# Bias rows of the log matmul moved to a bf16 high/low split, two state operations moved to GpSimd, and the steady-loop sums and reciprocal reordered

A Trainium2 kernel in Tile, reviewed for correctness before it was run.

## The reference

~~~python
import numpy as np
def setup_inputs():
    batch, seq_len, d_model = (16, 2048, 256)
    return {'w': np.random.randn(d_model).astype(np.float32) * 0.1, 'u': np.random.randn(d_model).astype(np.float32), 'k': np.random.randn(batch, seq_len, d_model).astype(np.float32), 'v': np.random.randn(batch, seq_len, d_model).astype(np.float32)}
def reference(w: np.ndarray, u: np.ndarray, k: np.ndarray, v: np.ndarray) -> np.ndarray:
    batch, seq_len, d_model = k.shape
    output = np.zeros_like(v)
    for b in range(batch):
        aa = np.zeros(d_model, dtype=np.float32)
        bb = np.zeros(d_model, dtype=np.float32)
        pp = np.full(d_model, -1e+38, dtype=np.float32)
        for t in range(seq_len):
            kk = k[b, t, :].copy()
            vv = v[b, t, :].copy()
            ww = u + kk
            qq = np.maximum(pp, ww)
            e1 = np.exp(pp - qq)
            e2 = np.exp(ww - qq)
            output[b, t, :] = (e1 * aa + e2 * vv) / (e1 * bb + e2 + 1e-08)
            ww = pp - w + kk
            qq = np.maximum(ww, kk)
            e1 = np.exp(ww - qq)
            e2 = np.exp(kk - qq)
            aa = e1 * aa + e2 * vv
            bb = e1 * bb + e2
            pp = qq
    return output.astype(np.float32)
import numpy as _np_drawn
_drawn = setup_inputs
def setup_inputs():
    _np_drawn.random.seed(64133007)
    return _drawn()
~~~

## The kernel before

This version passed the check below.

~~~python
from contextlib import ExitStack
import concourse.bass as bass
import concourse.tile as tile
from concourse import bass_utils, mybir
from concourse._compat import with_exitstack
F32 = mybir.dt.float32
F32R = mybir.dt.float32r
BF16 = mybir.dt.bfloat16
ALU = mybir.AluOpType
ACT = mybir.ActivationFunctionType
@with_exitstack
def kernel_body(
    ctx: ExitStack,
    tc: tile.TileContext,
    w: bass.AP,
    u: bass.AP,
    k: bass.AP,
    v: bass.AP,
    out: bass.AP,
):
    nc = tc.nc
    K = tc.keep_in_program_order
    PE, DVE, SC, POOL, SP = nc.tensor, nc.vector, nc.scalar, nc.gpsimd, nc.sync
    B, T, Dm = k.shape
    HS = 64
    TC = 2 * HS
    NST = T // TC
    D = 2 * Dm
    NP = 4 * NST
    RING = 12
    AHEAD = 6
    LAG = 10
    RS = 2.0 ** -20
    CAP = 54.0
    ON_DVE = (0, 1, NST - 1)
    consts = ctx.enter_context(tc.tile_pool(name="consts", bufs=1))
    kpool = ctx.enter_context(tc.tile_pool(name="kpool", bufs=AHEAD))
    vpool = ctx.enter_context(tc.tile_pool(name="vpool", bufs=5))
    vbpool = ctx.enter_context(tc.tile_pool(name="vbpool", bufs=4))
    rpool = ctx.enter_context(tc.tile_pool(name="rpool", bufs=6))
    small = ctx.enter_context(tc.tile_pool(name="small", bufs=2))
    tiny = ctx.enter_context(tc.tile_pool(name="tiny", bufs=1))
    ps = ctx.enter_context(tc.tile_pool(name="ps", bufs=1, space=bass.MemoryType.PSUM))
    kr_of, vr_of, VB = {}, {}, {}
    def v_mode(n):
        return "dma" if n >= LAG and n % 4 == 3 else "dve"
    def rows_of(x, n):
        c, p = divmod(n, 4)
        return x[4 * p:4 * p + 4, c * TC:(c + 1) * TC, :].rearrange("n t d -> t n d")
    def load_k(n, queue=SP):
        kr_of[n] = kpool.tile([128, 4, Dm], F32, tag="kr", name="kr")
        K(queue.dma_start(out=kr_of[n], in_=rows_of(k, n)))
    def load_v(n, queue=SP):
        if v_mode(n) == "dma":
            VB[n] = vbpool.tile([128, 4, Dm], BF16, tag="vb", name="vb")
            K(POOL.dma_start(out=VB[n], in_=rows_of(v, n)))
        else:
            vr_of[n] = vpool.tile([128, 4, Dm], F32, tag="vr", name="vr")
            K(queue.dma_start(out=vr_of[n], in_=rows_of(v, n)))
    def load(n):
        for x, f in ((n - 1, load_v), (n, load_k)) if n < LAG + AHEAD else ((n, load_k), (n, load_v)):
            if x < NP and (f == load_k or v_mode(x) != "dma"):
                f(x)
    def matrix(name, dt):
        return consts.tile([128, 128], dt, tag=name, name=name)
    def fill(ap, value):
        K(DVE.memset(ap.bitcast(F32) if ap.dtype == F32R else ap, value))
    GE, NE = ALU.is_ge, ALU.not_equal
    def select(ap, cmp, fill, base, cm, pattern):
        K(POOL.affine_select(out=ap, in_=ap, pattern=pattern, compare_op=cmp,
                             fill=fill, base=base, channel_multiplier=cm))
    M1, I1, Lx, COf = [matrix(x, F32) for x in ("M1", "I1", "Lx", "COf")]
    wuf = consts.tile([128, 2, Dm], F32, tag="wuf", name="wuf")
    CB_of = [consts.tile([128, 4, 128], BF16, tag=f"CB{j}", name=f"CB{j}") for j in range(2)]
    idle = CB_of[1].rearrange("p b x -> p (b x)")
    OH = consts.tile([128, 56], BF16, tag="OH", name="OH")
    Sel = consts.tile([128, 3, 2, 2, 4, 2], F32, tag="Sel", name="Sel")
    def load_row(eng, r, g0, x):
        K(eng.dma_start(out=wuf.rearrange("(g r) n d -> r g n d", r=32)[r, g0:4], in_=bass.AP(
            tensor=x.tensor, offset=x.offset, ap=[[0, 4 - g0], [0, 2], list(x.ap[0])])))
    K(POOL.memset(wuf[:, 0], 0.0))
    fill(wuf[:, 1], 0.0)
    fill(idle, 0.0)
    fill(M1, -1.0)
    fill(I1, 0.0)
    load_k(0)
    load_row(SC, 0, 0, w)
    load_row(SC, 1, 2, u)
    for n in range(1, AHEAD):
        load_k(n)
        load_v(n - 1)
    K(SC.preload_act_table_set("natural_log_exp_and_others"))
    for q in range(2):
        K(POOL.iota(COf[64 * q:64 * q + 64, :], pattern=[[0, 2], [1, HS]], base=-HS // 2 - q, channel_multiplier=0,
                    allow_small_or_imprecise_dtypes=True))
    select(M1, GE, 0.0, -1, -1, [[1, 128]])
    select(I1, NE, 1.0, 0, -1, [[1, 128]])
    for g in (2, 3):
        select(COf, NE, 1.0, -32 * g - 1, 1, [[0, 128]])
    NLE, NLZ, CO = matrix("NLE", F32R), matrix("NLZ", F32R), matrix("CO", F32R)
    K(DVE.tensor_scalar(NLE, M1, 0.5, None, ALU.add))
    for h in range(2):
        fill(NLE[HS * h:HS * h + HS, HS * (1 - h):HS * (2 - h)], 0.0)
    K(DVE.tensor_tensor(NLZ, NLE, I1, ALU.add))
    K(DVE.tensor_copy(CO, COf))
    fill(Lx, 1.0)
    fill(Sel, 0.0)
    fill(OH, 0.0)
    for h in range(2):
        fill(OH[HS * h:HS * h + HS, 24 + h:25 + h], 1.0)
        fill(OH[HS * h:HS * h + 1, 32 + h:33 + h], 1.0)
    for j, r in ((0, 0), (1, 8), (2, 64)):
        for h in range(2):
            select(Sel[:, j, h], NE, 1.0, -r - h, 1, [[-16, 2], [-2, 4], [-32, 2]])
    select(Lx, GE, 0.0, -1, -1, [[1, 128]])
    for h in range(2):
        select(Lx, NE, 1.0, -(HS * h + HS - 1), 1, [[0, 128]])
    WU = consts.tile([128, D], F32R, tag="WU", name="WU")
    mats = {"OH": OH, "Sel": Sel.rearrange("p a h n c i -> p (a h) n (c i)")}
    def out_matrices(*names):
        if "L" in names:
            for h in range(2):
                fill(Lx[HS * h:HS * h + HS, HS * (1 - h):HS * (2 - h)], 0.0)
        for name in names:
            x, f = I1 if name[0] == "I" else Lx, RS if name[-1] == "N" else 1.0
            mats[name] = matrix(name, BF16)
            K(DVE.tensor_single_scalar(mats[name], x, f, op=ALU.mult))
    EZR = consts.tile([128, 4, RING, 2, D], BF16, tag="EZR", name="EZR")
    KM = {}
    PS = ps.tile([128, 8, D], F32, tag="PS", name="PS")
    DENB, NUMB, MISC = PS[:, 4:6, :], PS[:, 6, :], PS[:, 7, :]
    TURNS = LAG
    def half(n, z):
        j = (2 * n + z) % 3 if n < TURNS else z
        return PS[:, 2 * j:2 * j + 2, :]
    def ez(n):
        return EZR[:, :, n % RING]
    def round_k(n):
        km = consts.tile([128, 4, Dm], F32R, tag=f"km{n % 2}", name="km") if n < 2 else KM[n - 2]
        K(DVE.tensor_copy(km, kr_of.pop(n)))
        KM[n] = km
    def logs(n):
        km = KM[n].rearrange("p (i n) d -> p i (n d)", i=2)
        def rows(q):
            for i in range(2):
                g = 32 * (2 * q + i)
                K(PE.matmul(half(n, q)[:, i, :], CO[g:g + 32, :], WU[g:g + 32, :], start=True, stop=False,
                            tile_position=(g, 0), skip_group_check=True))
        def steps(q):
            for i in range(2):
                K(PE.matmul(half(n, q)[:, i, :], (NLE, NLZ)[q], km[:, i, :], start=False, stop=True,
                            skip_group_check=True))
        rows(0)
        rows(1)
        steps(0)
        steps(1)
    def exps(n):
        if n < TURNS:
            for q in range(2):
                K(SC.activation(ez(n)[:, q], half(n, q), ACT.Exp))
        else:
            K(SC.activation(ez(n)[:, 0:2], PS[:, 0:4, :].rearrange("p (q i) x -> p q i x", q=2), ACT.Exp))
    def cast_v(n):
        mode = v_mode(n)
        if mode == "dma":
            return
        vb = vbpool.tile([128, 4, Dm], BF16, tag="vb", name="vb")
        vr = vr_of.pop(n)
        if mode == "act":
            K(SC.activation(vb, vr, ACT.Copy))
        elif mode == "pool":
            K(POOL.tensor_copy(vb, vr))
        else:
            K(DVE.tensor_copy(vb, vr))
        VB[n] = vb
    def times_v(n):
        vb = VB.pop(n).rearrange("p (i n) d -> p i (n d)", i=2)
        K(DVE.tensor_mul(ez(n)[:, 2:4], ez(n)[:, 0:2], vb.unsqueeze(1).broadcast_to([128, 2, 2, D])))
    st = {}
    A_of = [consts.tile([128, 6, 32], F32, tag=f"A{j}", name=f"A{j}") for j in range(2)]
    LL_of = [consts.tile([128, 2, 32, 3], F32, tag=f"LL{j}", name=f"LL{j}") for j in range(2)]
    F_of, P_of = [[consts.tile([128, 32, 3], F32, tag=f"{x}{j}", name=f"{x}{j}") for j in range(2)] for x in "FP"]
    AB_of = [consts.tile([128, 2, 2, 32], F32, tag=f"AB{j}", name=f"AB{j}") for j in range(2)]
    def state_start():
        fill(CB_of[0], 0.0)
        K(DVE.memset(LL_of[0][:, 0, :, 0:1], -100.0))
        K(DVE.memset(LL_of[1][:, 1, :, 2:3], 0.0))
        for F in F_of:
            K(DVE.memset(F[:, :, 0:1], -1.0e30))
        K(DVE.memset(AB_of[0][:, :, 0, :], 0.0))
    def sums(n):
        c, p = divmod(n, 4)
        t = MISC[:, 0:Dm]
        for o in range(2):
            x = 24 - 16 * o - 2 * p
            for j in range(4):
                q, i = divmod(j, 2)
                K(PE.matmul(t[32 * j:32 * j + 32, :], mats["OH"][:, x:x + 32],
                            ez(n)[:, 2 * q, i, Dm * o:Dm * o + Dm],
                            start=p == 0 and o == 0, stop=p == 3 and o == 1,
                            tile_position=(0, 32 * j), skip_group_check=True))
    def copy_sums(c):
        ts = tiny.tile([128, Dm], F32, tag="ts", name="ts")
        if c == NST - 1:
            K(DVE.tensor_copy(ts, MISC[:, 0:Dm]))
        else:
            K(SC.activation(ts, MISC[:, 0:Dm], ACT.Copy))
        st[c, "ts"] = ts
    def turn(c):
        TS = MISC[:, Dm:Dm + 192].rearrange("p (a n e m) -> p a n e m", a=6, n=2, e=2)
        ts = st.pop((c, "ts"))
        for e in range(2):
            K(PE.matmul(TS[:, :, :, e, :], ts[:, 128 * e:128 * e + 128], mats["Sel"], start=True, stop=True,
                        skip_group_check=True))
        st[c, "TS"] = TS.rearrange("p a n e m -> p a (n e m)")
    def state_logs(c):
        K(SC.activation(LL_of[c % 2][:, :, :, 1:3].rearrange("p a m h -> p a h m"),
                        st[c, "TS"][:, 0:4, :].rearrange("p (a h) x -> p a h x", a=2), ACT.Ln))
    def state_frames(c):
        E = DVE if c in ON_DVE else POOL
        LL, F = LL_of[c % 2], F_of[c % 2]
        for h, x in enumerate((LL_of[(c + 1) % 2][:, 1, :, 2:3], LL[:, 1, :, 1:2])):
            K(E.tensor_tensor(F[:, :, 1 + h:2 + h], x, LL[:, 1, :, 1 + h:2 + h], ALU.add))
    def state_scan(c):
        flat = [x.rearrange("p m s -> p (m s)") for x in (P_of[c % 2], F_of[c % 2], LL_of[c % 2][:, 0])]
        K(DVE.tensor_tensor_scan(*flat, 0.0, ALU.add, ALU.max))
    def state_offsets(c):
        E = DVE if c in ON_DVE else POOL
        A, P, F = [x[c % 2] for x in (A_of, P_of, F_of)]
        out = A.rearrange("p h m -> p m h")
        Q = tiny.tile([128, 32, 2], F32, tag="Q", name="Q")
        K(E.tensor_tensor(Q, P[:, :, 0:2], F[:, :, 1:3], ALU.add))
        K(E.tensor_tensor(out[:, :, 0:2], Q, P[:, :, 1:3], ALU.subtract))
        K(E.tensor_single_scalar(out[:, :, 2:4], Q, CAP, op=ALU.min))
        K(E.tensor_single_scalar(out[:, :, 4:6], P[:, :, 1:3], -1.0, op=ALU.mult))
        K(E.tensor_copy(LL_of[(c + 1) % 2][:, 0, :, 0:1], P[:, :, 2:3]))
    def state_weights(c):
        G = tiny.tile([128, 6, 32], F32, tag="G", name="G")
        K(SC.activation(G, A_of[c % 2], ACT.Exp))
        st[c, "G"] = G
    def state_chain(c):
        G, TS = st[c, "G"], st.pop((c, "TS"))
        AB = AB_of[c % 2]
        tb = tiny.tile([128, 2, 2, 32], F32, tag="tb", name="tb")
        if c:
            x = tiny.tile([128, 2, 32], F32, tag="x", name="x")
            K(DVE.tensor_mul(x, AB[:, :, 0, :], G[:, 0, :].unsqueeze(1).broadcast_to([128, 2, 32])))
        K(DVE.tensor_mul(tb, TS.rearrange("p (a h) x -> p a h x", a=3)[:, 0:3:2],
                         G[:, 4:6, :].unsqueeze(1).broadcast_to([128, 2, 2, 32])))
        K(DVE.tensor_add(AB[:, :, 1, :], x, tb[:, :, 0, :]) if c else DVE.tensor_copy(AB[:, :, 1, :], tb[:, :, 0, :]))
        CB = CB_of[c % 2]
        K(DVE.tensor_mul(bass.AP(tensor=CB.tensor, offset=CB.offset, ap=[list(CB.ap[0]), [64, 2], [32, 2], [129, 4], [4, 8]]),
                         AB.rearrange("p a h (b m) -> p a h b m", b=4),
                         G[:, 2:4, :].rearrange("p h (b m) -> p h b m", b=4).unsqueeze(1).broadcast_to([128, 2, 2, 4, 8])))
        st[c, "tb"] = tb
    def state_next(c):
        G, tb = st.pop((c, "G")), st.pop((c, "tb"))
        AB, nxt = AB_of[c % 2], AB_of[(c + 1) % 2]
        y = tiny.tile([128, 2, 32], F32, tag="y", name="y")
        K(POOL.tensor_mul(y, AB[:, :, 1, :], G[:, 1, :].unsqueeze(1).broadcast_to([128, 2, 32])))
        K(POOL.tensor_add(nxt[:, :, 0, :], y, tb[:, :, 1, :]))
        if 4 * c + 11 < NP:
            load_v(4 * c + 11)
    def turn_back(c):
        t = MISC[:, Dm:Dm + 128]
        for b in range(4):
            K(PE.matmul(t, CB_of[c % 2][:, b, :], mats["Id"], start=b == 0 and c == NST - 1, stop=b == 3,
                        skip_group_check=True))
        st[c, "CT"] = t
    def inject(c):
        cb = small.tile([128, 128], BF16, tag="cb", name="cb")
        K(DVE.tensor_copy(cb, st.pop((c, "CT"))))
        r0 = 4 * c % RING
        for q in range(2):
            for h in range(2):
                r, x = HS * h + HS - 1, 32 * (2 * q + h)
                K(POOL.dma_start(
                    out=EZR[r:r + 1, 2 * q, r0:r0 + 4, :, :].rearrange("o p i (b x) -> o (p i b) x", b=4),
                    in_=cb[x:x + 32, :]))
    RD = {}
    def den(n):
        for m, q in (("L", 0), ("Id", 1)):
            for i in range(2):
                K(PE.matmul(DENB[:, i, :], mats[m], ez(n)[:, q, i, :], start=q == 0, stop=q == 1,
                            skip_group_check=True))
    def recip(n, between=lambda: None):
        rd = rpool.tile([128, 2, D], F32, tag="rd", name="rd")
        for i in (slice(0, 1), slice(1, 2)) if n == NP - 1 else (slice(0, 2),):
            K(SC.activation(rd[:, i, :], DENB[:, i, :], ACT.Ln, scale=RS))
            between()
            K(SC.activation(rd[:, i, :], rd[:, i, :], ACT.Exp, scale=-1.0))
        RD[n] = rd
    def num(n, bank, i):
        for m, q in (("LN", 2), ("IdN", 3)):
            K(PE.matmul(bank, mats[m], ez(n)[:, q, i, :], start=q == 2, stop=q == 3, skip_group_check=True))
    def mult(n, bank, i):
        rd = RD[n]
        K(DVE.tensor_mul(rd[:, i, :], bank, rd[:, i, :]))
    def store(n):
        K(SP.dma_start(out=rows_of(out, n), in_=RD.pop(n).rearrange("p i (n d) -> p (i n) d", n=2)))
    def last_outputs(n, H):
        c, p = divmod(n, 4)
        for i in range(2):
            mult(n, H[:, i, :], i)
            for j, eng in ((0, SP), (1, SC)):
                b = 4 * p + 2 * i + j
                K(eng.dma_start(out=out[b, c * TC:(c + 1) * TC, :], in_=RD[n][:, i, Dm * j:Dm * j + Dm]))
    later = {}
    for c in range(NST):
        s = 4 * c + 3
        plan = [(s + 1, "act" if s + 1 < LAG else "recip", copy_sums), (s + 1, "pe", turn),
                (s + 2, "act", state_logs), (s + 2, "mid", state_frames), (s + 2, "scan", state_scan), (s + 2, "scan", state_offsets),
                (s + 3, "recip", state_weights), (s + 3, "chain", state_chain),
                (s + 4, "nums", turn_back), (s + 4, "mid", inject), (s + 4, "mid", state_next)]
        if c == 0:
            plan = [(s + 1, "act", copy_sums), (s + 1, "pe", turn), (s + 2, "act", state_logs),
                    (s + 2, "chain", state_frames), (s + 2, "chain", state_scan), (s + 2, "chain", state_offsets),
                    (s + 3, "act", state_weights), (s + 3, "chain", state_chain),
                    (s + 4, "logs", turn_back), (s + 4, "logs", inject), (s + 4, "round", state_next)]
        if c == 1:
            plan = [(s + 1, "act", copy_sums), (s + 1, "pe", turn), (s + 2, "act", state_logs),
                    (s + 2, "chain", state_frames), (s + 2, "chain", state_scan), (s + 2, "chain", state_offsets)] + plan[6:]
        if c == NST - 1:
            plan = [(s + 1, "copy", copy_sums), (s + 1, "turn", turn),
                    (s + 1, "post", state_logs), (s + 1, "mid", state_frames), (s + 1, "mid", state_scan), (s + 1, "mid", state_offsets),
                    (s + 2, "post", state_weights), (s + 2, "first", state_chain),
                    (s + 3, "turn", turn_back), (s + 3, "first", inject)]
        for slot, where, f in plan:
            later.setdefault((slot, where), []).append((f, c))
    def small_work(n, where):
        for f, c in later.pop((n, where), []):
            f(c)
    def idle_matmuls(n, bank):
        for _ in range(n):
            K(PE.matmul(bank, idle[:, 0:128], idle, start=True, stop=True, skip_group_check=True))
    idle_matmuls(10, MISC)
    round_k(0)
    K(SC.activation(WU, wuf.rearrange("p n d -> p (n d)"), ACT.Copy))
    logs(0)
    round_k(1)
    cast_v(0)
    for n in range(LAG):
        load(n + AHEAD)
        exps(n)
        if n % 4 == 0 and n:
            sums(n - 1)
        small_work(n, "act")
        small_work(n, "logs")
        logs(n + 1)
        if n % 4:
            sums(n - 1)
        small_work(n, "pe")
        idle_matmuls(2, NUMB)
        times_v(n)
        small_work(n, "chain")
        round_k(n + 2)
        small_work(n, "round")
        cast_v(n + 1)
        if n < 4:
            (state_start, lambda: out_matrices("L"), lambda: out_matrices("IdN", "LN"),
             lambda: out_matrices("Id"))[n]()
    for n in range(LAG, NP):
        q, qp = n - LAG, n - LAG - 1
        load(n + AHEAD)
        if qp >= 0:
            num(qp, NUMB, 0)
        den(q)
        small_work(n, "nums")
        if n % 2 == 0:
            sums(n - 1)
        exps(n)
        small_work(n, "act")
        recip(q, lambda: small_work(n, "recip"))
        if qp >= 0:
            mult(qp, NUMB, 0)
        small_work(n, "mid")
        if n + 2 < NP:
            round_k(n + 2)
        if n + 1 < NP:
            cast_v(n + 1)
        else:
            times_v(n)
        if qp >= 0:
            num(qp, NUMB, 1)
            mult(qp, NUMB, 1)
        small_work(n, "scan")
        if qp >= 0:
            store(qp)
        if n + 1 < NP:
            times_v(n)
            small_work(n, "chain")
            logs(n + 1)
        else:
            den(q + 1)
        if n % 2:
            sums(n - 1)
        small_work(n, "pe")
    sums(NP - 1)
    small_work(NP, "copy")
    late = []
    for n in range(NP, NP + LAG + 1):
        q, qp = n - LAG, n - LAG - 1
        H = PS[:, 2 * (n % 2):2 * (n % 2) + 2, :]
        for i in range(2):
            num(qp, H[:, i, :], i)
        small_work(n, "turn")
        if q < NP:
            recip(q, lambda: small_work(n, "recip"))
        small_work(n, "post")
        if q + 1 < NP:
            den(q + 1)
        small_work(n, "first")
        if qp == NP - 1:
            last_outputs(qp, H)
            break
        late.append((qp, H))
        if n != NP + 1:
            for x, bank in late:
                mult(x, bank, slice(0, 2))
                store(x)
            late = []
        small_work(n, "mid")
    assert not later
_INS = ['w', 'u', 'k', 'v']
_OUTS = [((16, 2048, 256), 'float32')]
def kernel(**inputs):
    import numpy as _np
    import concourse.bacc as _bacc
    import concourse.tile as _tile
    from concourse import mybir as _mybir
    from concourse.bass_utils import run_bass_kernel_spmd as _run
    nc = _bacc.Bacc("TRN2", target_bir_lowering=False, num_devices=1)
    arrays, args = {}, []
    for name in _INS:
        a = _np.ascontiguousarray(inputs[name])
        if a.dtype.kind in "iu":
            a = a.astype(_np.int64)
        arrays[f"in_{name}_dram"] = a
        args.append(nc.dram_tensor(f"in_{name}_dram", a.shape, _mybir.dt.from_np(a.dtype), kind="ExternalInput").ap())
    for i, (shape, dtype) in enumerate(_OUTS):
        dt = _mybir.dt.from_np(_np.dtype(dtype))
        args.append(nc.dram_tensor(f"out_{i}_dram", shape, dt, kind="ExternalOutput").ap())
    with _tile.TileContext(nc) as tc:
        kernel_body(tc, *args)
    r = _run(nc, [arrays], core_ids=[0])
    got = tuple(r.results[0][f"out_{i}_dram"] for i in range(len(_OUTS)))
    return got[0]
~~~

## The change

The decay and bonus rows that seed each log matmul become bf16 instead of float32r. Each 32-partition group now holds a rounded high part and, 16 partitions further on, the remainder, so one cheap bf16 matmul keeps nearly full precision, and one 256-wide row is broadcast over the two batches. `u` is loaded from the SP queue, and two small operations of `state_offsets` run on GpSimd for the first chunks. In the steady loop `sums(n - 1)` and `recip` move between the second `num` and its `mult`, to fill the engines more evenly.

~~~diff
--- before.py
+++ after.py
@@ -69,54 +69,60 @@
     def select(ap, cmp, fill, base, cm, pattern):
         K(POOL.affine_select(out=ap, in_=ap, pattern=pattern, compare_op=cmp,
                              fill=fill, base=base, channel_multiplier=cm))
     M1, I1, Lx, COf = [matrix(x, F32) for x in ("M1", "I1", "Lx", "COf")]
-    wuf = consts.tile([128, 2, Dm], F32, tag="wuf", name="wuf")
+    wuf = consts.tile([128, Dm], F32, tag="wuf", name="wuf")
+    WUH = consts.tile([128, Dm], BF16, tag="WUH", name="WUH")
+    Rest4 = consts.tile([128, 4, 2], F32, tag="Rest4", name="Rest4")
+    Rest = consts.tile([128, 1], F32, tag="Rest", name="Rest")
     CB_of = [consts.tile([128, 4, 128], BF16, tag=f"CB{j}", name=f"CB{j}") for j in range(2)]
     idle = CB_of[1].rearrange("p b x -> p (b x)")
     OH = consts.tile([128, 56], BF16, tag="OH", name="OH")
     Sel = consts.tile([128, 3, 2, 2, 4, 2], F32, tag="Sel", name="Sel")
     def load_row(eng, r, g0, x):
-        K(eng.dma_start(out=wuf.rearrange("(g r) n d -> r g n d", r=32)[r, g0:4], in_=bass.AP(
-            tensor=x.tensor, offset=x.offset, ap=[[0, 4 - g0], [0, 2], list(x.ap[0])])))
-    K(POOL.memset(wuf[:, 0], 0.0))
-    fill(wuf[:, 1], 0.0)
+        K(eng.dma_start(out=wuf.rearrange("(j r) d -> r j d", r=16)[r, 2 * g0:8], in_=bass.AP(
+            tensor=x.tensor, offset=x.offset, ap=[[0, 8 - 2 * g0], list(x.ap[0])])))
+    K(POOL.memset(wuf, 0.0))
     fill(idle, 0.0)
     fill(M1, -1.0)
     fill(I1, 0.0)
     load_k(0)
     load_row(SC, 0, 0, w)
-    load_row(SC, 1, 2, u)
-    for n in range(1, AHEAD):
+    load_k(1)
+    load_row(SP, 1, 2, u)
+    load_v(0)
+    for n in range(2, AHEAD):
         load_k(n)
         load_v(n - 1)
     K(SC.preload_act_table_set("natural_log_exp_and_others"))
     for q in range(2):
         K(POOL.iota(COf[64 * q:64 * q + 64, :], pattern=[[0, 2], [1, HS]], base=-HS // 2 - q, channel_multiplier=0,
                     allow_small_or_imprecise_dtypes=True))
     select(M1, GE, 0.0, -1, -1, [[1, 128]])
     select(I1, NE, 1.0, 0, -1, [[1, 128]])
-    for g in (2, 3):
-        select(COf, NE, 1.0, -32 * g - 1, 1, [[0, 128]])
-    NLE, NLZ, CO = matrix("NLE", F32R), matrix("NLZ", F32R), matrix("CO", F32R)
+    for x in (65, 81, 97, 113):
+        select(COf, NE, 1.0, -x, 1, [[0, 128]])
+    NLE, NLZ, CO = matrix("NLE", F32R), matrix("NLZ", F32R), matrix("CO", BF16)
     K(DVE.tensor_scalar(NLE, M1, 0.5, None, ALU.add))
     for h in range(2):
         fill(NLE[HS * h:HS * h + HS, HS * (1 - h):HS * (2 - h)], 0.0)
     K(DVE.tensor_tensor(NLZ, NLE, I1, ALU.add))
     K(DVE.tensor_copy(CO, COf))
+    fill(Rest4, 0.0)
     fill(Lx, 1.0)
     fill(Sel, 0.0)
     fill(OH, 0.0)
     for h in range(2):
         fill(OH[HS * h:HS * h + HS, 24 + h:25 + h], 1.0)
         fill(OH[HS * h:HS * h + 1, 32 + h:33 + h], 1.0)
+    select(Rest4, NE, -1.0, -16, 1, [[-32, 4], [-1, 2]])
     for j, r in ((0, 0), (1, 8), (2, 64)):
         for h in range(2):
             select(Sel[:, j, h], NE, 1.0, -r - h, 1, [[-16, 2], [-2, 4], [-32, 2]])
     select(Lx, GE, 0.0, -1, -1, [[1, 128]])
     for h in range(2):
         select(Lx, NE, 1.0, -(HS * h + HS - 1), 1, [[0, 128]])
-    WU = consts.tile([128, D], F32R, tag="WU", name="WU")
+    WU = consts.tile([128, Dm], BF16, tag="WU", name="WU")
     mats = {"OH": OH, "Sel": Sel.rearrange("p a h n c i -> p (a h) n (c i)")}
     def out_matrices(*names):
         if "L" in names:
             for h in range(2):
@@ -143,9 +149,10 @@
         km = KM[n].rearrange("p (i n) d -> p i (n d)", i=2)
         def rows(q):
             for i in range(2):
                 g = 32 * (2 * q + i)
-                K(PE.matmul(half(n, q)[:, i, :], CO[g:g + 32, :], WU[g:g + 32, :], start=True, stop=False,
+                K(PE.matmul(half(n, q)[:, i, :], CO[g:g + 32, :],
+                            WU[g:g + 32, :].unsqueeze(1).broadcast_to([32, 2, Dm]), start=True, stop=False,
                             tile_position=(g, 0), skip_group_check=True))
         def steps(q):
             for i in range(2):
                 K(PE.matmul(half(n, q)[:, i, :], (NLE, NLZ)[q], km[:, i, :], start=False, stop=True,
@@ -225,16 +232,17 @@
         flat = [x.rearrange("p m s -> p (m s)") for x in (P_of[c % 2], F_of[c % 2], LL_of[c % 2][:, 0])]
         K(DVE.tensor_tensor_scan(*flat, 0.0, ALU.add, ALU.max))
     def state_offsets(c):
         E = DVE if c in ON_DVE else POOL
+        E2 = POOL if c < NST - 1 else DVE
         A, P, F = [x[c % 2] for x in (A_of, P_of, F_of)]
         out = A.rearrange("p h m -> p m h")
         Q = tiny.tile([128, 32, 2], F32, tag="Q", name="Q")
         K(E.tensor_tensor(Q, P[:, :, 0:2], F[:, :, 1:3], ALU.add))
         K(E.tensor_tensor(out[:, :, 0:2], Q, P[:, :, 1:3], ALU.subtract))
         K(E.tensor_single_scalar(out[:, :, 2:4], Q, CAP, op=ALU.min))
-        K(E.tensor_single_scalar(out[:, :, 4:6], P[:, :, 1:3], -1.0, op=ALU.mult))
-        K(E.tensor_copy(LL_of[(c + 1) % 2][:, 0, :, 0:1], P[:, :, 2:3]))
+        K(E2.tensor_single_scalar(out[:, :, 4:6], P[:, :, 1:3], -1.0, op=ALU.mult))
+        K(E2.tensor_copy(LL_of[(c + 1) % 2][:, 0, :, 0:1], P[:, :, 2:3]))
     def state_weights(c):
         G = tiny.tile([128, 6, 32], F32, tag="G", name="G")
         K(SC.activation(G, A_of[c % 2], ACT.Exp))
         st[c, "G"] = G
@@ -333,10 +341,12 @@
     def idle_matmuls(n, bank):
         for _ in range(n):
             K(PE.matmul(bank, idle[:, 0:128], idle, start=True, stop=True, skip_group_check=True))
     idle_matmuls(10, MISC)
+    K(DVE.tensor_reduce(Rest, Rest4.rearrange("p g j -> p (g j)"), mybir.AxisListType.X, ALU.add))
     round_k(0)
-    K(SC.activation(WU, wuf.rearrange("p n d -> p (n d)"), ACT.Copy))
+    K(SC.activation(WUH, wuf, ACT.Copy))
+    K(DVE.scalar_tensor_tensor(WU, WUH, Rest, wuf, ALU.mult, ALU.add))
     logs(0)
     round_k(1)
     cast_v(0)
     for n in range(LAG):
@@ -365,13 +375,10 @@
         if qp >= 0:
             num(qp, NUMB, 0)
         den(q)
         small_work(n, "nums")
-        if n % 2 == 0:
-            sums(n - 1)
         exps(n)
         small_work(n, "act")
-        recip(q, lambda: small_work(n, "recip"))
         if qp >= 0:
             mult(qp, NUMB, 0)
         small_work(n, "mid")
         if n + 2 < NP:
@@ -381,8 +388,11 @@
         else:
             times_v(n)
         if qp >= 0:
             num(qp, NUMB, 1)
+        sums(n - 1)
+        recip(q, lambda: small_work(n, "recip"))
+        if qp >= 0:
             mult(qp, NUMB, 1)
         small_work(n, "scan")
         if qp >= 0:
             store(qp)
@@ -391,10 +401,8 @@
             small_work(n, "chain")
             logs(n + 1)
         else:
             den(q + 1)
-        if n % 2:
-            sums(n - 1)
         small_work(n, "pe")
     sums(NP - 1)
     small_work(NP, "copy")
     late = []
~~~

## The check

The check is the build for the chip, then a run in the instruction-level simulator with its race detector on. The run must end, and the outputs must be finite and agree with the reference within bounds. The ways it can end:

A. it passes
B. a data race: two accesses to the same memory (SBUF, PSUM or DRAM) that nothing orders, a PSUM bank conflict among them
C. a semaphore race: a wait that different increments can meet, or an increment or clear that is not ordered with a wait and can change what the wait sees
D. deadlock or hang: instructions wait on each other for ever, whether the build finds the cycle, the simulator stops, or the run times out
E. NaN or inf turns up in an output or on the way
F. wrong values: finite, but they differ from the reference by more than the check allows
G. a read of memory that was never written or still holds another tile's data, or an access out of bounds
H. the build refuses the kernel: no space, an operand or instruction that the hardware rules do not allow, or a check of the builder such as low-precision accumulation
I. the chip stops the program with an error

## The review, before the run

**Split rows.** `"(j r) d -> r j d", r=16` puts `w` on partitions 0, 16, …, 112. `[r, 2 * g0:8]` with `g0=2` puts `u` on 65, 81, 97 and 113. The source APs are [8, 256] and [4, 256], which match. `memset(wuf, 0.0)` covers every other partition.

`Rest4` is -1 where p = 16 + 32g + j, with g in 0..3 and j in 0..1. `Rest` is therefore -1 on 16, 17, 48, 49, 80, 81, 112 and 113, and 0 elsewhere. `WUH*Rest + wuf` gives the rounded value on 0, 32, 64, 96, 65 and 97, and the remainder on 16, 48, 80, 112, 81 and 113. Partitions 17 and 49 stay zero.

`COf` holds the same ramp on all partitions of each half, so the remainder rows meet the right coefficients. The ones sit on 65, 81, 97 and 113, matching `u`. The integers -33..31 are exact in bf16. The residual is about 2^-18 of `w`, times 33: near 4e-5 in the exponent, below the bf16 rounding of `EZR`.

**Order of the set-up.** `Rest4` goes DVE fill, Pool select, DVE reduce. `wuf` goes Pool memset, two DMAs, ScalarE copy, DVE combine. All are tile accesses that Tile tracks. The two DMAs are now on different queues but write disjoint partitions.

**MISC bank (bank 7), least trust in scheduling.** `turn_back` runs with `start=False` except for the last chunk. It needs the written bits of columns 256:384 clear. As the Trainium skill's PSUM page says, a starting matmul clears bits over the whole bank in the quadrants it writes.
- `turn(c)` at n=4c+4, "pe", sets the bits.
- `sums(4c+4)` has p=0, o=0 and starts in all four quadrants. It runs at n=4c+5, now mid-trip, and clears them.
- `turn_back(c)` at n=4c+7, "nums", finds them clear: b=0 overwrites and b=1..3 add.
- `turn(c)` also clears columns 0:256, but `sums(4c+3)` is earlier in that trip and `sums(4c+4)` is in the next, so no open sum is lost.

For c=2 to 14, `copy_sums(c)` sits inside `recip` at n=4c+4. `sums(n - 1)` now stands directly before `recip`, so it reads complete sums. `sums(4c+4)` overwrites them only in the next trip.

The first loop ends with `sums(8)` and the second begins with `sums(9)`. The last trip does `sums(62)`, then `sums(63)` follows the loop. None is skipped or doubled. For c=1, `turn` is at 8, `sums(8)` at 9 and `turn_back` at 11: safe.

**DENB and NUMB.** `recip(q)` still precedes the next `den`, including `den(q + 1)` at n=63. `mult(qp, NUMB, 0)` uses `RD[qp]` from the previous trip. `num(qp, NUMB, 1)` still follows that `mult`.

**Ring.** `inject(c)` at 4c+7 follows `sums(4c+3)` at 4c+4 and precedes `den(4c)` at 4c+10. Slot reuse after 12 is unchanged.

**State work.** `state_weights` in "recip" at s+3 follows `state_offsets` at s+2 and precedes `state_chain`. `E2` makes Pool write `out[:, :, 4:6]` and the `LL` seed for c=0 and c=1. ScalarE and DVE readers come later in program order. No engine waits on later work, so no cycle appears. In code order at most two `rd` tiles are live in the loop, against six slots.

**Matmul.** The four row groups still write four separate banks, and bf16 then float32r accumulate in fp32. CO and WU are both bf16.

**Least trust.** The build is the doubtful place. The row matmul gives a [32, 2, 256] broadcast operand against a 2-D [128, 512] output, where other matmuls here match shapes exactly. `tensor_reduce` and `scalar_tensor_tensor` are new and called positionally. The element counts agree at 512, the reduction output is fp32, and the scalar is a [128, 1] fp32 column. SBUF use falls.

A 0.79, B 0.03, C 0.01, D 0.02, E 0.01, F 0.04, G 0.02, H 0.07, I 0.01

Forecast: A

## The result

The version passed the check. It also gave the right result on a Trainium2 chip.

## An earlier try

An earlier version of this change produced NaN or inf:

~~~text
NonfiniteError: dt.float32@PS_184_set+3840:[[4096, 128], [1, 128]]_acted has 4096 nonfinite elements, 25%
~~~

From that version to this one:

~~~diff
--- before.py
+++ after.py
@@ -378,7 +378,6 @@
         small_work(n, "nums")
         exps(n)
         small_work(n, "act")
-        recip(q, lambda: small_work(n, "recip"))
         if qp >= 0:
             mult(qp, NUMB, 0)
         small_work(n, "mid")
@@ -390,11 +389,13 @@
             times_v(n)
         if qp >= 0:
             num(qp, NUMB, 1)
+        sums(n - 1)
+        recip(q, lambda: small_work(n, "recip"))
+        if qp >= 0:
             mult(qp, NUMB, 1)
         small_work(n, "scan")
         if qp >= 0:
             store(qp)
-        sums(n - 1)
         if n + 1 < NP:
             times_v(n)
             small_work(n, "chain")
~~~

## Which parts matter

Each of these was run through the same check:

- the change without its part at lines 88 to 100 (from `load_row(SC, 1, 2, u)`) of the kernel before: was refused by the build ("AssertionError: matmul: lhsT has dtype dt.float32r and rhs dt.bfloat16; when either input is float32 or float32r both must have the same dtype (the compiler back end fails NEFF generation with NCC_IBIR034 "Mixing of 32-bit and non-32-bit Matmult inputs not supported"); tensor_copy one operand into a tile of the other's dtype /   line 450, in kernel: kernel_body(tc, *args) /   line 347, in kernel_body: logs(0)")

## Why

**Sums before their copy.** For c = 2 to 14 the plan puts `copy_sums` at slot `s + 1` under "recip". It is therefore called from inside `recip`, in trip 4c+4. The last share of chunk c is `sums(4c+3)`, which is `sums(n - 1)` in that same trip. The code now reads `sums(n - 1)` and then `recip(q, lambda: small_work(n, "recip"))`. The PE writes to `MISC[:, 0:Dm]` come first in program order, and Tile makes the ScalarE read wait for them.

The earlier try decides this point. It left `recip` in its old place and called `sums(n - 1)` after `store(qp)`, so in trip 12 `copy_sums(2)` came before `sums(11)`. Tile orders accesses as the code writes them, so there is no race, only a read that comes too soon.

With p = 0, 1 and 2 added, the rows of p = 3 had received only zeros. The ones of `OH` land on rows 16o + 2p + h and 8 more, so p = 3 owns 8 of every 32 rows. `turn` passed those zeros on and `Ln` took them.

The message agrees. `PS_184_set+3840` is 7·512 + 256, the start of `TS`. The 128 columns are `[:, 0:4, :]`, the operand of `state_logs`. The 4096 elements, 25%, are one p out of four. The trip is counted from the code; the message does not name it.

**The rest of bank 7.** `turn_back(c)` runs with `start=False` except for the last chunk, so it needs clear written-bits on its columns.
- `turn(c)` sets them in trip 4c+4, after `sums(4c+3)`.
- `sums(4c+4)`, with `start=p == 0 and o == 0`, clears them in all four quadrants in trip 4c+5.
- `turn_back(c)` comes in trip 4c+7.

The Trainium skill's PSUM page says that a start clears bits and not data. `state_chain(c)` in trip 4c+6 can therefore still read `TS` after that start. Had `sums(4c+4)` moved past `turn_back(c)`, the transposed state would have been added onto old `TS` values in the columns of the `e=1` matmul of `turn(c)` (not run).

**High and low rows.** `Rest` is -1 on partitions 16 and 17 of each 32-row group. `WU` holds the value rounded to bf16 on rows 0 and 1 of a group and the remainder 16 rows further on. `COf` carries the same ramp on both w rows, and ones on 65, 81, 97 and 113 for `u`. The ramp's integers -33 to 31 are exact in bf16. Without the remainder, an error of up to about 2^-8 of `w` would be multiplied by up to 33 in the exponent (not run).

**Operand dtypes.** The row matmul cannot pair a float32r `CO` with a bf16 `WU`. With the part at lines 88 to 100 left out, `CO` stays float32r and the build refuses it: "lhsT has dtype dt.float32r and rhs dt.bfloat16". That run stopped at `logs(0)`, so it says nothing of the load order or the `select` points in the same part.

**GpSimd share.** `E2` changes the engine only for c = 0 and 1. Pool reads `P` after the DVE scan, and the later readers of `A` and `LL` follow in program order, which Tile guards.

**Not settled.** No run separates the `E2` change, the u load on SP or the remainder rows from the rest. The margin to the check's bound is not shown.

## On a chip

The version also gave the right result on a Trainium2 chip, as stated with the result. By the Trainium skill's PSUM page, misplaced written-bits give wrong numbers and no error on silicon, so that comparison is what supports the bank 7 order there. Nothing shown covers other inputs or speed.

## The review in hindsight

The forecast was right. The deciding step is "`sums(n - 1)` now stands directly before `recip`, so it reads complete sums", which is the very order that the earlier try had wrong.

The closing "Least trust" went to the build, and the build took the operand shapes and the new calls. The sums and `recip` order, which the earlier try had wrong, stood under "least trust in scheduling" and got no statement of what an incomplete sum would do.

Two gaps did no harm. The review followed the written-bits past `sums(4c+4)` but did not say that the `TS` data survives it for `state_chain`. It also called the high rows "the rounded value" without noting that they are rounded by the DVE write of `WU`, while the remainder is taken against the ScalarE cast in `WUH`. The split is tight only if the two casts round alike.

## What to carry to other kernels

When a call that takes a callback is moved, or a producer of what the callback reads, list what the callback runs in each trip and check that every producer of its inputs still comes earlier in the code. Tile orders accesses as written, so a reader placed before the last accumulation of matmuls that carry `skip_group_check=True`, as here, gets a partial sum and no race report; in the earlier try that became a logarithm of zero.

When a matmul operand changes from float32r to bf16, change its partner too, because the build refuses a float32r and bf16 pair, and check what the rounding does to both. For a PSUM matmul without a start flag, find which earlier start clears its bits and recheck that order after every move.
